# A change to a kernel

A Trainium2 kernel in raw Bass. Each change is traced through the code before it is run; then its result is given, and at the end why.

## The inputs

From the reference program:

~~~python
D_MODEL = 1024
BATCH = 1
SEQ = 256
DEPTH = 1
GRID_W = 64
CTX_LEN = 256
HEAD_DIM = 64
GLA_WIDTH = D_MODEL // 4
RWKV_WIDTH = D_MODEL // 4
SSD_WIDTH = D_MODEL - GLA_WIDTH - RWKV_WIDTH
GLA_HEADS = GLA_WIDTH // HEAD_DIM
GLA_DV = HEAD_DIM
GLA_DK = HEAD_DIM // 2
GLA_KEY_WIDTH = GLA_HEADS * GLA_DK
GLA_GATE_RANK = 16
GLA_GATE_TAU = 16.0
GLA_CHUNK = 16
RWKV_HEADS = RWKV_WIDTH // HEAD_DIM
RWKV_N = HEAD_DIM
RWKV_DECAY_RANK = 32
RWKV_A_RANK = 32
RWKV_GATE_RANK = 64
RWKV_DECAY_SCALE = 0.606531
RWKV_LN_EPS = 64e-5
SSD_HEADS = SSD_WIDTH // HEAD_DIM
SSD_P = HEAD_DIM
SSD_N = 128
SSD_GROUPS = 2
SSD_CONV = 4
SSD_CHUNK = 64
N_EXPERTS = 32
TOP_K = 4
D_FF = D_MODEL
SWIGLU_LIMIT = 7.0
SWIGLU_ALPHA = 1.702
NORM_EPS = 1e-6
GLA_COLS = 2 * GLA_KEY_WIDTH + 2 * GLA_WIDTH + 2 * GLA_GATE_RANK
RWKV_COLS = 3 * RWKV_WIDTH + 2 * RWKV_DECAY_RANK + RWKV_A_RANK + RWKV_GATE_RANK
SSD_XBC = SSD_WIDTH + 2 * SSD_GROUPS * SSD_N
IN_COLS = GLA_COLS + RWKV_COLS + SSD_COLS
~~~

The reference program's inputs, by name, type and shape:

~~~text
x: float32 [1, 256, 1024]
c: float32 [1, 1024]
ctx: float32 [1, 256, 1024]
c_ctx: float32 [1024]
w_ada: float32 [1, 1024, 6144]
b_ada: float32 [1, 6144]
norm1_g: float32 [1, 1024]
norm2_g: float32 [1, 1024]
w_in: float32 [1, 1024, 3280]
gla_gate_w: float32 [1, 2, 16, 128]
gla_gate_b: float32 [1, 2, 128]
gla_norm_g: float32 [1, 4, 64]
rw_mu: float32 [1, 2, 928]
rw_w0: float32 [1, 2, 256]
rw_w2: float32 [1, 2, 32, 256]
rw_a0: float32 [1, 256]
rw_a2: float32 [1, 32, 256]
rw_g2: float32 [1, 64, 256]
rw_kk: float32 [1, 256]
rw_ka: float32 [1, 256]
rw_rk: float32 [1, 4, 64]
rw_lnx_g: float32 [1, 4, 64]
rw_lnx_b: float32 [1, 4, 64]
ssd_conv_w: float32 [1, 4, 1024]
ssd_conv_b: float32 [1, 1024]
ssd_dt_bias: float32 [1, 2, 8]
ssd_a_log: float32 [1, 2, 8]
ssd_d: float32 [1, 8]
ssd_norm_g: float32 [1, 512]
w_out: float32 [1, 1024, 1024]
router_w: float32 [1, 1024, 32]
router_b: float32 [1, 32]
moe_w_gu: float32 [1, 32, 1024, 2048]
moe_b_gu: float32 [1, 32, 2048]
moe_w_down: float32 [1, 32, 1024, 1024]
moe_b_down: float32 [1, 32, 1024]
final_norm_g: float32 [1024]
~~~

## The kernel

This version passes the check below. Parts that the changes do not touch are left out, as marked.

~~~python
from contextlib import ExitStack
import concourse.bass as bass
import numpy as np
from concourse import mybir
from concourse.alu_op_type import AluOpType as ALU
F32 = mybir.dt.float32
I32 = mybir.dt.int32
ACT = mybir.ActivationFunctionType
P = 128
D, L, NT = 1024, 256, 512
KD = D // P
GRID_W = 64
# ... lines 13 to 16 left out
WORDS = 53152
RING = 8
PER = 6
GROUP = 4
# ... lines 21 to 28 left out
C_GBLK = C_DIAG2 + 1
C_IOTA = C_GBLK + 2
C_SMALL = C_IOTA + 1
C_N = C_SMALL + 3
# ... lines 33 to 68 left out
        g, _, before, _ = self.at[name]
# ... lines 70 to 74 left out
        g, value, _, _ = self.at[name]
# ... lines 76 to 79 left out
        g, _, before, _ = self.at[name]
        eng.wait_ge(self.free[g], before + parts)
    def emptied(self, eng, name):
        g, _, _, after = self.at[name]
# ... lines 84 to 86 left out
PROJ = {
# ... lines 88 to 91 left out
    "B": (tile(SSD0 + 1024), tile(SSD0 + 1152)),
    "C": (tile(SSD0 + 1280, True), tile(SSD0 + 1408, True)),
# ... lines 94 to 102 left out
W_GROUPS = [("ll", "gq"), ("gv", "og"), ("B", "C"), ("xs0", "xs1"), ("z0", "z1"), ("rk", "rr"), ("sg", "rv")]
# ... lines 104 to 106 left out
    return sum(n for _, n in ranges_of(g))
# ... lines 108 to 118 left out
ADA_AFTER = {("ll", 0): 1, ("gq", 1): 2, ("gv", 0): 1, ("gv", 1): 1, ("og", 0): 1, ("og", 1): 1, ("B", 1): 1, ("z0", 0): 1,
             ("xs0", 1): 2, ("xs1", 0): 1, ("xs1", 1): 1, ("z0", 1): 1, ("z1", 0): 1, ("z1", 1): 1}
BUSY_ADA = 5
DOUBLINGS = 6
TILE_ORDER = ((0, 1, 2, 3), (1, 0, 3, 2))
def round_table():
# ... lines 125 to 128 left out
    t += [("B", 0, 1), ("C", 1, 1), ("ada1", 4, 1), ("mt1", 4, 1), ("xs0", 0, 1), ("xs1", 1, 1), ("gS", 3, 1), ("z0", 0, 1), ("z1", 1, 1)]
# ... lines 130 to 132 left out
    t += [("st", 1, 1), ("rv", 0, 1), ("rz0", 1, 1), ("rz1", 1, 1), ("ra", 1, 1), ("rkn", 0, 1), ("rg", 1, 1), ("rvt", 0, 1)]
# ... lines 134 to 192 left out
def hybrid_block(nc, a):
    with ExitStack() as ctx:
        sem = lambda name: ctx.enter_context(nc.semaphore(name))
        arena = ctx.enter_context(nc.sbuf_tensor("arena", [P, WORDS], F32))
        ints = ctx.enter_context(nc.sbuf_tensor("ints", [P, 2 * EXTRA + 8], I32))
        PS = ctx.enter_context(nc.psum_tensor("PS", [P, 8, 512], F32))
        class Area:
            def __init__(self, start, end):
                self.at, self.end = start, end
            def take(self, *shape):
                n = int(np.prod(shape))
                ap = arena[:, self.at:self.at + n]
                self.at += n
                assert self.at <= self.end, (self.at, self.end, shape)
                if len(shape) == 2:
                    ap = ap.rearrange("p (a b) -> p a b", a=shape[0])
                if len(shape) == 3:
                    ap = ap.rearrange("p (a b c) -> p a b c", a=shape[0], b=shape[1])
                if len(shape) == 4:
                    ap = ap.rearrange("p (a b c d) -> p a b c d", a=shape[0], b=shape[1], c=shape[2])
                return ap
        keep = Area(0, WORDS)
        C = keep.take(C_N, P)
# ... lines 216 to 218 left out
        w0b, gbb = keep.take(512), keep.take(256)
        dtb, alog, rbb = keep.take(16), keep.take(16), keep.take(E)
        W2A, gwb, g2w = keep.take(512), keep.take(256), keep.take(256)
        dtw_at = keep.at
        dtw, rtw = keep.take(KD, 16), keep.take(KD, E)
        mats = arena[:, mats_at:keep.at]
        dtw_and_next = arena[:, dtw_at:dtw_at + KD * 16 + 16]
        csil = keep.take(KD, 32)
        modrow = keep.take(512)
        mod = keep.take(48, 2)
        A1, A2 = keep.take(KD, 2), keep.take(KD)
        small = keep.take(64)
        muc, dcol = keep.take(8), keep.take(4)
        xT, cat = keep.take(KD, L), keep.take(KD, L)
        slots = [None] * 14
        for s in (2, 3, 4, 5, 0, 1):
            slots[s] = keep.take(2048)
        big0 = keep.at - 4096
        u_area = Area(keep.at, WORDS)
        rT, lowT, sgT = u_area.take(2, L), u_area.take(NT), u_area.take(L)
        kT, vT = u_area.take(2, NT), u_area.take(2, NT)
        after_rwkv_inputs = u_area.at
        KQ, gkc, gvT, gog, lgT = u_area.take(2, L), u_area.take(L), u_area.take(2, NT), u_area.take(2, L), u_area.take(NT)
        sz, xsT, BT, CT = u_area.take(4, L), u_area.take(4, NT), u_area.take(2, NT), u_area.take(2, L)
        scratch0 = u_area.at
        xtok, hT = None, None
        tail = Area(WORDS - 8192, WORDS)
        xtok, hT = tail.take(4, D), tail.take(KD, NT)
        for s in range(2):
            slots[12 + s] = hT.rearrange("p k t -> p (k t)")[:, 2048 * s:2048 * s + 2048]
        sa = Area(scratch0, WORDS - 8192)
        diagR = sa.take(4, P)
        sb_ = Area(scratch0, WORDS - 4096)
        dtk = sb_.take(4, 16)
        adt, wct, cumc = sb_.take(4, 16), sb_.take(2, 16), sb_.take(4, 16)
        dtmp = sb_.take(3, 64)
        ea = sb_.take(16)
        xtk, Btok = sb_.take(4, 512), sb_.take(2, 256)
        xw_at = sb_.at
        xw = sb_.take(2, 2, 512)
        scF, scB = sb_.take(2, 3, P), sb_.take(2, 3, P)
        gs_ = Area(sb_.at, WORDS - 4096)
        Sst = sb_.take(2, 512)
        eD, EI, CI, WD = sb_.take(2, 768), sb_.take(2, 512), sb_.take(2, 512), sb_.take(2, 768)
        xa = Area(xw_at, xw_at + 2048)
        gE, gkt = xa.take(2, 256), xa.take(2, P)
        ssq = arena[:, xw_at:xw_at + 1024].rearrange("p (a b) -> p a b", a=4)
        gkw, gvk = gs_.take(2, 256), gs_.take(4, 256)
        gSt = gs_.take(2, 256)
        gcum, qI = gs_.take(2, L), gs_.take(2, L)
        lv, lk = gs_.take(2, 512), gs_.take(2, 512)
        att = gs_.take(4, 2, L)
        gz = att[:, 0:2].rearrange("p h a b -> p (h a) b")
# ... lines 272 to 288 stand in the diff
        ktmp = [arena[:, big0 + 1024 * i:big0 + 1024 * i + 1024].rearrange("p (a b) -> p a b", a=2) for i in range(2)]
        level_masks = Area(C_LEVEL * P, C_GBLK * P)
        QG = [level_masks.take(4, 2, 64) for _ in range(2)]
        rhop = [ra.take(2, 2, 2, 64) for _ in range(2)]
# ... lines 293 to 299 stand in the diff
        Z = [Z[d].rearrange("p (i o) x k -> p i o x k", i=2) for d in range(2)]
# ... lines 301 to 311 stand in the diff
        assert ra.at <= WORDS
        osq = Z[0].rearrange("p i o x k -> p (i o x k)")[:, 0:512]
        bon_tmp = eb[0].rearrange("p a b c -> p (a b c)")[:, 0:512]
# ... lines 315 to 321 stand in the diff
        bdn, m5r, fgr = bgrow, hg[:, 1].rearrange("p k t -> p (k t)"), hg[:, 0].rearrange("p k t -> p (k t)")
        this_e = ma.take(SLOTS)
        gates, spos = ma.take(2, E), ma.take(2, E)
        wide = ma.take(2, E + 4)
        lgt = wide[:, :, 0:E]
        top8 = ma.take(2, 8)
        ibase = ma.take(E + EXTRA)
        cand, onehot = ma.take(4), ma.take(EXTRA)
        xpos = ma.take(4)
        after = lambda first, n: Area(first.offset, first.offset + n)
        masks = Area(C_TXB * P, C_IOTA * P)
        m5h, glu, lin, sgm = (masks.take(512) for _ in range(4))
        biases = after(w0b, 768)
        act_, selw = biases.take(512), biases.take(2, 2, SLOTS)
        factors = after(W2A, 1024)
        ye, actT = factors.take(512), factors.take(4, 2, SLOTS)
        rows = after(csil, 768)
        SW, sel = rows.take(2, L), rows.take(2, 2 * SLOTS)
        gT = after(rtw, 256).take(L)
        small_masks = after(C[:, C_SMALL, :], 256)
        rt1, rt2 = small_masks.take(2, E), small_masks.take(2, E)
        left = small_masks.take(2, E + 4)
        BD = slice(64, 64 + E)
        r2 = sgm[:, 0:L]
# ... lines 346 to 352 stand in the diff
        free = [sem(f"pair_free{g}") for g in range(5)]
        R = Rounds(round_table(), full, free)
        bank_full = [sem(f"bank_full{g}") for g in range(8)]
        bank_free = [sem(f"bank_free{g}") for g in range(8)]
        Q = Rounds(rwkv_round_table(), bank_full, bank_free)
        named = lambda names: [sem(n) for n in names.split()]
        ident_in = sem("ident_in")
        consts_in, params_in, x_in, mats_in, xT_in = named("consts_in params_in x_in mats_in xT_in")
        late_in = sem("late_in")
        zeroed = sem("zeroed")
        slot_full = {s: sem(f"slot_full{s}") for s in (0, 1, 2, 3, 4, 5, 12, 13)}
        ring_full = [sem(f"ring_full{r}") for r in range(RING + 2)]
        ring_free = [sem(f"ring_free{r}") for r in range(RING + 2)]
        slot_free = {s: sem(f"slot_free{s}") for s in (0, 1, 2, 3, 4, 5, 12, 13)}
        vec_step, act_step, moe_vec = named("vec_step act_step moe_vec")
        pool_step, kk_norm = named("pool_step kk_norm")
        silu_c, squares1, var1, root_ready, diag_ready, mod_ready = named("silu_c squares1 var1 root_ready diag_ready mod_ready")
        conv_init, conv_silu = named("conv_init conv_silu")
        dt_abs, dt_exp, dt_ready, ctx_w, xw_ready = named("dt_abs dt_exp dt_ready ctx_w xw_ready")
        E_ready, w_ready, ssq_ready, sn_std = named("E_ready w_ready ssq_ready sn_std")
        gz_abs, gz_exp, g_ready, gkw_ready, qi_exp, qi_ready = named("gz_abs gz_exp g_ready gkw_ready qi_exp qi_ready")
# ... lines 374 to 380 stand in the diff
        sel_ready, selw_ready, gathered, hg_ready, glu_ready, sig_ready, act_ready = named(
            "sel_ready selw_ready gathered hg_ready glu_ready sig_ready act_ready")
        ye_ready, selT_done, sw_ready, scattered, bias_gated = named("ye_ready selT_done sw_ready scattered bias_gated")
        actT_done, actT_ready, te_ready, extra_pos = named("actT_done actT_ready te_ready extra_pos")
        f_sq, f_var, fg_ready, out_ready, out_done = named("f_sq f_var fg_ready out_ready out_done")
        def pair(name, n=1024):
            g = R.group(name)
            if g == 4:
                return PS[:, 7, 0:min(n, 512)]
            return PS[:, 2 * g:2 * g + 2, :].rearrange("p a b -> p (a b)")[:, 0:n]
        def bank_of(name):
            return PS[:, 2 * R.group(name) + 1, :]
        def o_of(h):
            return h % 2 * 2 + h // 2
        def bank(name, n=512):
            return PS[:, Q.group(name), 0:n]
        def kept(j):
            return slice(PLAIN, SERIES + 1) if j < DOUBLINGS - 2 else slice(PLAIN, SERIES + 1, 2) if j == DOUBLINGS - 2 else slice(SERIES, SERIES + 1)
        def doubled(name, u, j):
            return PS[:, Q.group(name) + u, 0:384].rearrange("p (m x t) -> p m x t", m=2, x=3)[:, :, kept(j), :]
        def banks(name, n):
            b = Q.group(name)
            return PS[:, b:b + 2, 0:n].rearrange("p b (c y) -> p b c y", c=2)
        def small_mask(i, *shape):
            m = C[:, C_SMALL:C_SMALL + 3, :].rearrange("p a b -> p (a b)")[:, 64 * i:64 * i + 64]
            for _ in shape:
                m = m.unsqueeze(1)
            return m.to_broadcast([P, *shape, 64])
        def tile_of(s, d):
            return TILE_ORDER[d][s]
        def tile_cols(s, d):
            return slice(tile_of(s, d) * P, tile_of(s, d) * P + P)
        def lat_cols(s, d):
            return slice((tile_of(s, d) - 2) * P, (tile_of(s, d) - 1) * P)
        def state(d, i):
            return Nv[d][:, d, :, :] if i == 1 else Sh[d][:, i - 2, :, :]
        def chunk_of(i, d):
            return i % 2 if d == 0 else 1 - i % 2
        def Cb(i, n=1):
            return C[:, i:i + n, :].rearrange("p a b -> p (a b)")
        loads = [(s, 2, "ada", 2 * m) for m, s in enumerate((0, 2, 4, 12))]
        def streamed(kind, n):
            return (2 * ((n + 1) % 2), 2, "in", n) if kind == "in" else (4 + n % 2, 1, "ada", n)
        used, n_ada = [], 8
        for g, names in enumerate(W_GROUPS):
            for name in names:
                for j in range(len(PROJ[name])):
                    if name == names[-1] and j == len(PROJ[name]) - 1:
                        used.append(("in", g))
                    for _ in range(ADA_AFTER.get((name, j), 0)):
                        used.append(("ada", n_ada))
                        n_ada += 1
# ... lines 433 to 437 left out
        place, before = {}, {}
# ... lines 439 to 447 left out
            s = place["in", n][0]
            lo = {0: big0, 2: big0 - 8192}[s]
            w = width_of(n)
            return arena[:, lo:lo + KD * w].rearrange("p (k c) -> p k c", k=KD)
        w_in_at = [sum(P * KD * width_of(b) for b in range(g)) for g in range(len(W_GROUPS))]
        gu_k = a["moe_w_gu"][0].rearrange("e (j p i) c -> e j p (i c)", p=P, i=2)
        dn_k = a["moe_w_down"][0].rearrange("e (j p i) c -> e j p (i c)", p=P, i=4)
        def ring_at(m, i, s, past=False):
            q = PER * i + s
            r, used = q % RING, q // RING
            here = isinstance(m, int) and m == AHEAD
            if here and q in (4, 5):
                return RING + q - 4, 0
            if r in (4, 5) and (here or past):
                used -= 1
            return r, m * 3 + used
        def extra_at(j, s):
            return s, j + (E * PER // RING - (1 if s in (4, 5) else 0))
        block = ctx.enter_context(nc.Block())
        @block.sync
        def _(sp):
            def slot_wait(kind, n):
                for s, count in before[kind, n]:
                    sp.wait_ge(slot_free[s], count)
            def load_ada(n):
                s = place["ada", n][0]
                slot_wait("ada", n)
                if n < 8:
                    first = arena[:, slots[s].offset:slots[s].offset + 4096]
                    sp.dma_start(first, a["ada_first"][n // 2].rearrange("p k c -> p (k c)")).then_inc(slot_full[s], 16)
                else:
                    sp.dma_start(slots[s], a["ada_rest"][n - 8]).then_inc(slot_full[s], 16)
            sp.dma_start(prm, a["params"]).then_inc(params_in, 16)
            sp.dma_start(Cb(C_ID), a["consts"][:, 0:P]).then_inc(ident_in, 16)
            for n in (0, 2, 4):
                load_ada(n)
            sp.dma_start(xtok, a["tokens"]).then_inc(x_in, 16)
            load_ada(6)
            sp.dma_start(mats, a["mats"]).then_inc(mats_in, 16)
            sp.dma_start(Cb(1, C_N - 1), a["consts"][:, P:]).then_inc(consts_in, 16)
            for s, _, kind, n in loads[4:]:
                if kind == "in":
                    size = KD * width_of(n)
                    slot_wait("in", n)
                    sp.dma_start(w_in_tile(n).rearrange("p k c -> p (k c)"), a["w_in"][w_in_at[n]:w_in_at[n] + P * size].rearrange("(p x) -> p x", p=P))\
                        .then_inc(slot_full[s], 16)
                elif kind == "ada":
                    load_ada(n)
            sp.dma_start(xT, a["xT"]).then_inc(xT_in, 16)
            def load_slot(r, e, s):
                src = gu_k[bass.ds(e, 1), s, :, :] if s < 4 else dn_k[bass.ds(e, 1), s - 4, :, :]
                sp.dma_start(ring[r], src.rearrange("a p c -> p (a c)")).then_inc(ring_full[r], 16)
            for n in range(4):
                if n == 2:
                    sp.wait_ge(ssq_ready, 1)
                    for q in range(2):
                        load_slot(q, 0, q)
                    sp.wait_ge(rw_in, 8)
# ... lines 506 to 516 stand in the diff
                        load_slot(RING + x, AHEAD * GROUP, 4 + x)
                if used:
                    sp.wait_ge(ring_free[r], used)
                elif r in (4, 5):
                    for x in range(2):
                        sp.wait_ge(slot_free[2 * r - 6 + x], base[2 * r - 6 + x])
                elif r == 6:
                    R.emptied(sp, "n2")
                    sp.wait_ge(h2_scaled, KD)
                    R.arrived(sp, "xk0")
                    R.arrived(sp, "xk1")
                elif r == 7:
                    R.arrived(sp, "hk0")
                    R.arrived(sp, "hk1")
                load_slot(r, q // PER, q % PER)
            def load_group(m, past=False):
                for i in range(GROUP):
                    for s in range(PER):
                        r, used = ring_at(m, i, s, past)
                        if r < RING:
                            sp.wait_ge(ring_free[r], used)
                            load_slot(r, m * GROUP + i, s)
            with sp.Fori(1, AHEAD) as m:
                load_group(m)
            load_group(AHEAD)
            with sp.Fori(AHEAD + 1, E // GROUP) as m:
                load_group(m, True)
            R.emptied(sp, "lst")
            extra = sp.value_load(ints[0:1, 0:1], min_val=0, max_val=EXTRA)
            with sp.If(extra > 0):
                with sp.Fori(0, extra) as j:
                    e = sp.value_load(ints[0:1, bass.ds(j + 8, 1)], min_val=0, max_val=E - 1)
                    for s in range(PER):
                        r, used = extra_at(j, s)
                        sp.wait_ge(ring_free[r], used)
                        load_slot(r, e, s)
            for i in range(2):
                sp.wait_ge(out_ready, i + 1)
                sp.dma_start(a["out"][0, i * P:(i + 1) * P, :], result[:, i, :]).then_inc(out_done, 16)
            sp.wait_ge(out_done, 32)
        @block.gpsimd
        def _(pool):
            pool.memset(csil, 0.0).then_inc(zeroed, 1)
            B = lambda i: pc[:, 88 + i:89 + i]
            steps = [0]
            def run(ins):
                ins.then_inc(pool_step, 1)
                steps[0] += 1
                pool.wait_ge(pool_step, steps[0])
            R.emptied(pool, "gc")
            for i, b in enumerate((P,) + NC_LEVELS):
                nb = L // (2 * b)
                F_ = gcum[:, 0, :].rearrange("p (n h w) -> p n h w", n=nb, h=2)
# ... lines 570 to 579 left out
            R.emptied(pool, "ra")
            R.emptied(pool, "rk")
            R.arrived(pool, "rkn")
            for c in range(2):
                run(pool.tensor_scalar(ktmp[0][:, c, :], ba[:, c, :], -1.0, B(20 + c), ALU.add, ALU.mult))
# ... lines 585 to 590 left out
            for c in range(2):
                run(pool.tensor_scalar(bon[:, c, :], rT[:, c, :], B(22 + c), None, ALU.mult))
            pool.tensor_tensor(bon, bon, kT[:, :, L:NT], ALU.mult).then_inc(rw_pre, 1)
            pool.wait_ge(gla_done, 1)
            def set_hats(s, d):
                pool.wait_ge(rw_in, 2 * s + d + 1)
# ... lines 597 to 600 left out
                pool.tensor_tensor(by_chunk(beh[d]), by_chunk(be[d]), w, ALU.mult).then_inc(hats_ready, 1)
                pool.tensor_tensor(by_chunk(kah[d]), by_chunk(ka[d]), w, ALU.mult).then_inc(hats_ready, 1)
# ... lines 603 to 606 left out
            def set_diag(s, d):
# ... lines 608 to 610 left out
                pool.tensor_tensor(diagW[d], small_mask(S_ID, 2, 2), w, ALU.mult).then_inc(diag_set, 1)
# ... lines 612 to 624 left out
            pool.wait_ge(cat_ready, 1)
# ... lines 626 to 629 left out
        def _(act):
            steps = [0]
            def step(ins):
                ins.then_inc(act_step, 1)
                steps[0] += 1
# ... lines 635 to 642 left out
            act.activation(csil[:, :, 0:2].rearrange("p k s -> p s k"), pc[:, 48:64].rearrange("p (s k) -> p s k", s=2), ACT.Silu)\
               .then_inc(silu_c, 1)
            act.wait_ge(x_in, 16)
            for i in range(4):
                act.activation((cat, xsT)[i // 2].rearrange("p k t -> p (k t)")[:, 1024 * (i % 2):1024 * (i % 2) + 1024], xtok[:, i, :], ACT.Square,
# ... lines 648 to 662 left out
            conv = {"B": (BT, 4, NT), "C": (CT, 6, L), "xs0": (xsT[:, 0:2, :], 0, NT), "xs1": (xsT[:, 2:4, :], 2, NT)}
# ... lines 664 to 681 left out
            act.activation(lowT[0:64, :], lowT[0:64, :], ACT.Tanh).then_inc(rw_tanh, 1)
# ... lines 683 to 714 left out
            conv_start("B")
            level_exp(2)
            conv_start("C")
            level_exp(3)
            conv_end("B")
            conv_end("C")
# ... lines 721 to 741 left out
            for q in range(4):
# ... lines 743 to 751 left out
                if q == 2:
# ... lines 753 to 756 left out
                    R.arrived(act, "ra")
                    for c in range(2):
                        ins = act.activation(ba[:, c, :], pair("ra")[:, 512 * c:512 * c + 512], ACT.Sigmoid,
# ... lines 760 to 762 left out
                    R.drained("ra", ins)
# ... lines 764 to 769 left out
            def decays(s, d):
                name = f"cu{s}{d}"
                Q.arrived(act, name)
                if s:
                    act.wait_ge(rw_in, 2 * (s - 1) + d + 1)
                cu = bank(name).rearrange("p (c x t) -> p x c t", c=2, x=2)
                step(act.activation(eb[d][:, 0, :, :], cu[:, 0, :, :], ACT.Exp))
                step(act.activation(eb[d][:, 1, :, :], cu[:, 0, :, :], ACT.Exp, scale=-1.0))
                Q.drained(name, act.activation(eb[d][:, 2, :, :], cu[:, 1, :, :], ACT.Exp))
# ... lines 779 to 812 left out
            s2 = ssq.rearrange("p a b -> p (a b)")
            inverse_root(s2[:, 512:1024], s2[:, 0:512]).then_inc(sn_std, 1)
# ... lines 815 to 844 left out
            for k in range(KD):
                act.wait_ge(h2_scaled, k + 1)
                act.activation(h2T[:, k, :], h2T[:, k, :], ACT.Identity, bias=mod[:, 24 + k, 0:1]).then_inc(h2_ready, 1)
# ... lines 848 to 870 left out
            def expert(m, i, gathers):
                n = m * GROUP + i
# ... lines 873 to 892 left out
            with act.Fori(0, E // GROUP - 1) as m:
                for i in range(GROUP):
                    expert(m, i, True)
            for i in range(GROUP):
                expert(E // GROUP - 1, i, i < 2)
# ... lines 898 to 924 left out
        def _(dve):
            steps = [0]
            def step(ins):
                ins.then_inc(vec_step, 1)
                steps[0] += 1
# ... lines 930 to 934 left out
            B = lambda i, n=1: pc[:, 88 + i:88 + i + n]
            dve.wait_ge(params_in, 16)
            run(dve.tensor_tensor(muc, B(0, 8), B(8, 8), ALU.add))
# ... lines 938 to 994 left out
            conv = {"B": (BT, 4, NT), "C": (CT, 6, L), "xs0": (xsT[:, 0:2, :], 0, NT), "xs1": (xsT[:, 2:4, :], 2, NT)}
            def convolve(i, name):
# ... lines 997 to 999 left out
                for j in range(2):
                    taps = [(k - 2, B(28 + 8 * k + tile_ + j)) for k in (0, 1, 3)]
                    add_neighbours(dst[:, j, :], pair(name)[:, 512 * j:512 * j + n], n, taps, name, j == 1)
            def shift(name, c, *dsts):
                R.arrived(dve, name)
                for j, (dst, m, n) in enumerate(dsts):
                    src = pair(name)[0:m, 512 * j:512 * j + n]
                    run(dve.tensor_scalar(dst[0:m, :], src, muc[0:m, c + j:c + j + 1], None, ALU.mult))
                    add_neighbours(dst[0:m, :], src, n, [(-1, B(c + j)[0:m, :]), (1, B(8 + c + j)[0:m, :])], name, j == len(dsts) - 1)
# ... lines 1009 to 1012 left out
            shift("ll", 6, (lowT, 96, NT))
# ... lines 1014 to 1049 left out
            convolve(0, "B")
            modulation_row(1)
            convolve(1, "C")
# ... lines 1053 to 1065 left out
            R.drained("gS", dve.tensor_tensor(gSt, pair("gS", 512).rearrange("p (a b) -> p a b", a=2),
                                              Cb(C_GBLK, 2).unsqueeze(1).to_broadcast([P, 2, 256]), ALU.mult))
# ... lines 1068 to 1107 left out
            for q in range(2):
                step(dve.scalar_tensor_tensor(out=gO[:, q, :], in0=gO[:, q, :], scalar=B(72 + q), in1=gsq[:, q, :], op0=ALU.mult, op1=ALU.mult))
            settle()
            R.emptied(dve, "og")
            dve.tensor_tensor(cat[:, 0:2, :], gO, gog, ALU.mult).then_inc(gla_done, 1)
# ... lines 1113 to 1134 left out
                                       CT[:, g:g + 1, :].to_broadcast([P, 2, L]), ALU.mult))
                sf, sbk = scF[:, g].rearrange("p a b -> p (a b)"), scB[:, g].rearrange("p a b -> p (a b)")
                for i, (lo, hi, src, col) in enumerate(((0, 256, sf[:, 0:256], dtk[:, 2, h:h + 1]),
                                                        (256, 384, sf[:, 256:384], dtk[:, 3, h:h + 1]),
                                                        (384, 512, sbk[:, 0:128], dtk[:, 2, 8 + h:9 + h]),
                                                        (512, 768, sbk[:, 128:384], dtk[:, 3, 8 + h:9 + h]))):
                    ins = dve.scalar_tensor_tensor(out=w[:, lo:hi], in0=e[:, lo:hi], scalar=col, in1=src, op0=ALU.mult, op1=ALU.mult)
                    if i < 3:
                        step(ins)
                ins.then_inc(w_ready, 1)
            def gather_heads(q):
                R.arrived(dve, f"yp{q}")
                R.drained(f"yp{q}", dve.scalar_tensor_tensor(out=cat[:, 4 + q, :], in0=xsT[:, q, L:NT], scalar=dcol[:, q:q + 1],
                                                            in1=pair(f"yp{q}", L), op0=ALU.mult, op1=ALU.add))
            dve.wait_ge(conv_silu, 4)
            for q in range(4):
                if q:
                    dve.wait_ge(w_ready, 2 * q)
                exponents(2 * q)
                exponents(2 * q + 1)
                if q:
                    gather_heads(q - 1)
                weights(2 * q)
                weights(2 * q + 1)
                if q < 2:
                    R.arrived(dve, f"rz{q}")
                    ins = dve.tensor_tensor(lw[:, 2 * q:2 * q + 2, :], pair(f"rz{q}").rearrange("p (a b) -> p a b", a=2),
                                            w0b.unsqueeze(1).to_broadcast([P, 2, 512]), ALU.add)
                    R.drained(f"rz{q}", ins)
                if q == 0:
                    for c in range(2):
                        step(dve.tensor_scalar(kk[:, c, :], kT[:, c, :], B(18 + c), None, ALU.mult))
                    settle()
                    dve.tensor_tensor(ktmp[0], kk, kk, ALU.mult).then_inc(kk_sq, 1)
                    run(dve.tensor_copy(ktmp[1], kk))
                if q == 1:
                    shift("rv", 4, (vT[:, 0, :], P, NT), (vT[:, 1, :], P, NT))
                if q == 2:
                    R.arrived(dve, "rkn")
                    R.drained("rkn", dve.tensor_scalar(kk.rearrange("p a b -> p (a b)"), pair("rkn"), 1e-12, None, ALU.add))
                    dve.wait_ge(rz_sig, 1)
                    dve.tensor_scalar(lw, lw, -DECAY, None, ALU.mult).then_inc(lw_ready, 1)
            gather_heads(3)
            R.emptied(dve, "yp3")
            R.emptied(dve, "z0")
            R.emptied(dve, "z1")
            run(dve.tensor_tensor(cat[:, 4:8, :], cat[:, 4:8, :], sz, ALU.mult))
            dve.tensor_tensor(ssq, cat[:, 4:8, :], cat[:, 4:8, :], ALU.mult).then_inc(ssq_ready, 1)
            s2 = ssq.rearrange("p a b -> p (a b)")
            def ssd_variance():
                R.arrived(dve, "sn")
                R.drained("sn", dve.tensor_scalar(s2[:, 0:512], pair("sn", 512), 1.0 / 256, EPS, ALU.mult, ALU.add))
# ... lines 1187 to 1194 stand in the diff
                cols, t = tile_cols(s, d), tile_of(s, d)
                by_chunk = lambda ap: ap.rearrange("p c (q t) -> p c q t", q=2)
                EP, EM, EX = eb[d][:, 0], eb[d][:, 1], eb[d][:, 2]
                Q.emptied(dve, f"cu{s}{d}")
                if s:
                    Q.arrived(dve, f"ak{s - 1}{d}")
                    dve.wait_ge(hats_ready, 4 * (s - 1) + 2 * d + 2)
                if s >= 2:
                    Q.arrived(dve, f"at{s - 2}{d}")
                step(dve.tensor_tensor(AR[d][:, s % 2, :, :, 0, :], by_chunk(kk[:, :, cols]), by_chunk(EX), ALU.mult))
                step(dve.scalar_tensor_tensor(out=be[d], in0=ba[:, :, cols], scalar=-1.0, in1=EM, op0=ALU.mult, op1=ALU.mult))
                if s >= 2:
                    step(dve.tensor_tensor(AR[d][:, s % 2, :, :, 1, :], by_chunk(rT[:, :, lat_cols(s, d)]), by_chunk(EP), ALU.mult))
                at = 63 if d == 0 else 0
                step(dve.tensor_copy(wc[d][:, :, 2 * t:2 * t + 2], EP[:, :, at:at + 65:64]))
                dve.tensor_tensor(ka[d], kT[:, :, cols], EM, ALU.mult).then_inc(rw_in, 1)
            def doubled_out(s, j, d):
                name = f"D{j}{s}{d}"
                Q.arrived(dve, name)
                Q.drained(name, dve.tensor_copy(XT[d][:, s % 2, 0, :, kept(j), :], doubled(name, 0, j)))
            def heads(ap):
                return ap.rearrange("p (b c) t -> p b c t", b=2)
            def mix_matrices(s, d):
                name = f"ab{s}{d}"
                Q.arrived(dve, name)
                if s >= 2:
                    Q.arrived(dve, f"D{DOUBLINGS - 1}{s - 2}{d}")
                y = banks(name, 384)
                step(dve.tensor_tensor(XT[d][:, s % 2, :, :, TURNED, :], y[:, :, :, 0:64], small_mask(strict_t[d], 2, 2), ALU.mult))
                if s >= 2:
                    step(dve.tensor_tensor(heads(mb[d][:, s - 2]), y[:, :, :, 64:128], small_mask(incl[d], 2, 2), ALU.mult))
                Q.drained(name, dve.tensor_tensor(XT[d][:, s % 2, :, :, PLAIN, :], y[:, :, :, 128:192], small_mask(strict[d], 2, 2), ALU.mult))
            def key_matrices(s, d):
                name = f"ak{s}{d}"
                Q.arrived(dve, name)
                if s:
                    Q.arrived(dve, f"bv{s - 1}{d}")
                y = banks(name, 256)
                ins = dve.tensor_tensor(heads(bm[d]), y[:, :, :, 0:64], small_mask(strict_t[d], 2, 2), ALU.mult)
                if s >= 2:
                    step(ins)
                    ins = dve.tensor_tensor(heads(mk[d][:, s - 2]), y[:, :, :, 64:128], small_mask(incl[d], 2, 2), ALU.mult)
                Q.drained(name, ins)
            def transitions_out(s):
                for d in range(2):
                    name = f"mt{s}{d}"
                    Q.arrived(dve, name)
                    dve.wait_ge(diag_set, 2 * s + d + 1)
                    if s:
                        Q.arrived(dve, f"rs{2 * s - 1}{d}")
                    Q.drained(name, dve.tensor_tensor(MT[d], banks(name, 128), diagW[d], ALU.add))
            def states_out(i):
# ... lines 1247 to 1310 left out
            dve.tensor_tensor(osq, flat(oT), flat(oT), ALU.mult).then_inc(squares_ready, 1)
# ... lines 1312 to 1315 left out
            for c in range(2):
                step(dve.tensor_scalar(oT[:, c, :], oT[:, c, :], B(24 + c), B(26 + c), ALU.mult, ALU.add))
# ... lines 1318 to 1320 left out
            dve.tensor_tensor(cat[:, 2:4, :], oT, rgt, ALU.mult).then_inc(cat_ready, 1)
            dve.wait_ge(cat_ready, 1)
            for i in range(2):
                R.arrived(dve, f"w{i}")
                dve.wait_ge(xT_in, 16)
                for j in range(4):
                    k = 4 * i + j
                    ins = dve.scalar_tensor_tensor(out=xT[:, k, :], in0=pair(f"w{i}")[:, L * j:L * j + L], scalar=mod[:, 16 + k, 0:1],
                                                   in1=xT[:, k, :], op0=ALU.mult, op1=ALU.add)
# ... lines 1330 to 1334 left out
                half = flat(xT[:, 4 * i:4 * i + 4, :])
                dve.tensor_tensor(sq2[:, 4 * L * i:4 * L * i + 4 * L], half, half, ALU.mult).then_inc(squares_ready, 1)
# ... lines 1337 to 1339 left out
            for k in range(KD):
                dve.scalar_tensor_tensor(out=h2T[:, k, :], in0=xT[:, k, :], scalar=A2[:, k:k + 1], in1=r2,
# ... lines 1342 to 1370 left out
            slot_ids = C[:, C_IOTA, :][:, 0:SLOTS]
            def select_pair(first):
                for i in range(2):
                    for b in range(2):
                        ins = dve.tensor_scalar(sel[:, i, SLOTS * b:SLOTS * b + SLOTS], slot_ids, spos[:, i, bass.ds(first + b, 1)], None, ALU.is_equal)
# ... lines 1376 to 1378 left out
            lastc = C[:, C_IOTA, :]
# ... lines 1380 to 1405 left out
            def expert(m, i, weighs, selects, closing=None, past=False):
                n = m * GROUP + i
# ... lines 1408 to 1454 left out
            LAST = E // GROUP - 1
            with dve.Fori(0, AHEAD) as m:
                for i in range(GROUP):
                    expert(m, i, True, i % 2 == 1)
            for i in range(GROUP):
                expert(AHEAD, i, True, i % 2 == 1)
            with dve.Fori(AHEAD + 1, LAST) as m:
                for i in range(GROUP):
                    expert(m, i, True, i % 2 == 1, None, True)
            for i in range(GROUP):
                expert(LAST, i, i < GROUP - 1, False, (None, None, overflow_places, overflow_list)[i], True)
# ... lines 1466 to 1483 left out
        def _(pe):
# ... lines 1485 to 1498 left out
            def modulation(n):
# ... lines 1500 to 1504 left out
                for j in range(4):
                    at = slots[s].offset + 512 * j + (2048 * (n % 2) if n < 8 else 0)
                    ins = mm(pair(f"ada{i}")[32 * j:32 * j + 32, 0:512], csil[:, n % 8, :], arena[:, at:at + 512],
# ... lines 1508 to 1554 left out
            for t in range(4):
                ins = mm(pair("dt")[:, 16 * t:16 * t + 16], dt_quarters[:, t * P:t * P + P], C[:, C_IOTA, 80:96])
# ... lines 1557 to 1644 left out
            project_in("B", 0)
            level(0, 0)
            project_in("B", 1, early)
            level(0, 1)
            project_in("B", 1, late)
            project_in("C", 0)
            project_in("C", 1)
# ... lines 1652 to 1759 left out
            def decay_logits(x):
                pe.wait_ge(rw_tanh, 1)
                R.claim(pe, f"rz{x}")
                for t in range(2):
                    ins = mm(pair(f"rz{x}")[:, 512 * t:512 * t + 512], lowT[0:64, (2 * x + t) * P:(2 * x + t + 1) * P], W2A[0:64, :])
# ... lines 1765 to 1786 left out
            R.claim(pe, "ra")
            for c in range(2):
                ins = mm(pair("ra")[:, 512 * c:512 * c + 512], W2A[64:96, c * P:c * P + P], lowT[64:96, :])
            R.filled("ra", ins)
# ... lines 1791 to 1817 left out
            def mix_matrices(s):
                for d in range(2):
                    name, lat = f"ab{s}{d}", s >= 2
                    pe.wait_ge(rw_in, 2 * s + d + 1)
# ... lines 1822 to 1824 left out
                    for c in range(2):
                        for q in range(2):
                            for p in range(2):
                                mv = AR[d][halves(p), s % 2, c, q, 0:2 if lat else 1, :]
                                mm(out[halves(q), p, 192 * c:192 * c + (128 if lat else 64)].rearrange("p (x t) -> p x t", t=64), be[d][halves(p), c, halves(q)], mv)
                        for q in range(2):
                            for p in range(2):
                                ins = mm(out[halves(q), p, 192 * c + 128:192 * c + 192], AR[d][halves(p), s % 2, c, q, 0, :], be[d][halves(p), c, halves(q)])
                    Q.filled(name, ins)
            def key_matrices(s):
                for d in range(2):
# ... lines 1836 to 1838 left out
                    for c in range(2):
                        for q in range(2):
                            for p in range(2):
                                mv = AR[d][halves(p), s % 2, c, q, 0:2 if lat else 1, :]
                                ins = mm(out[halves(q), p, P * c:P * c + (128 if lat else 64)].rearrange("p (x t) -> p x t", t=64), ka[d][halves(p), c, halves(q)], mv)
                    Q.filled(name, ins)
            def tokens(s):
                for d in range(2):
# ... lines 1847 to 1849 left out
                    for x, src in enumerate((beh[d], kah[d])):
# ... lines 1851 to 1870 left out
            def double(s, j, d):
# ... lines 1872 to 1883 left out
                for m in range(2):
# ... lines 1885 to 1888 left out
                    first = TURNED if j < DOUBLINGS - 2 else SERIES
                    for r, u in tiles:
                        x = XT[d][halves(r), s % 2, u, m]
                        ins = mm(out(r, u)[:, m, first:SERIES + 1, :], x[:, PLAIN, :], x[:, first:SERIES + 1, :], start=False, stop=m == 1, skip=True)
# ... lines 1893 to 2025 left out
            def project(i, tiles_k):
                for k in tiles_k:
# ... lines 2028 to 2030 left out
                    w = slots[s].rearrange("p (k c) -> p k c", k=2)[:, k % 2, :]
                    for j in range(4):
                        m = 4 * i + j
                        ins = mm(pair(f"w{i}")[:, L * j:L * j + L], w[:, m * P:m * P + P], cat[:, k, :],
# ... lines 2035 to 2042 left out
            pe.wait_ge(squares_ready, 1)
# ... lines 2044 to 2048 left out
            pe.wait_ge(cat_ready, 1)
# ... lines 2050 to 2058 left out
            def block_squares(i):
                pe.wait_ge(squares_ready, 2 + i)
# ... lines 2061 to 2068 left out
            def residual(t):
                R.claim(pe, f"xk{t}")
                for k in range(KD):
                    ins = mm(pair(f"xk{t}")[:, k * P:k * P + P], xT[:, k, t * P:t * P + P], ident, start=k % 4 == 0, stop=False, skip=True)
                R.filled(f"xk{t}", ins)
            def by_token(t):
                R.claim(pe, f"hk{t}")
                for k in range(KD):
                    ins = pe.transpose(pair(f"hk{t}")[:, k * P:k * P + P], h2T[:, k, t * P:t * P + P], ident)
# ... lines 2078 to 2081 left out
            for k in range(KD):
                pe.wait_ge(h2_ready, k + 1)
                j = k % 4
                ins = mm(pair("rt")[32 * j:32 * j + 32, 0:L], rtw[:, k, :], h2T[:, k, :], start=k < 4, stop=k >= 4, skip=True)
# ... lines 2086 to 2088 left out
            for t in range(2):
                ins = mm(pair("rs")[:, E * t:E * t + E], partial[:, t * P:t * P + P], C[:, C_IOTA, 96:128])
# ... lines 2091 to 2167 left out
            def expert(m, i, gathers, opening=None, closing=None, past=False):
                n = m * GROUP + i
                at = lambda s: ring_at(m, i, s, past)
                first = isinstance(m, int) and n == 0
                def scatter_before():
                    if not first:
# ... lines 2174 to 2177 left out
                if i % 2 == 0:
                    pe.wait_ge(hg_ready, n + (1 if first else 2))
                up(n, at, lambda k: hg[:, i // 2, k, SLOTS * (i % 2):SLOTS * (i % 2) + SLOTS], scatter_before, first)
                if opening:
                    opening()
                if not first:
# ... lines 2184 to 2214 left out
            def gates_by_expert():
                R.claim(pe, "gt")
                pe.wait_ge(mask_ready, 2)
                for t in range(2):
                    mm(pair("gt")[0:96, 0:1], msk3[:, t, :], C[:, C_ONE, 0:1], start=t == 0, stop=t == 1)
# ... lines 2220 to 2224 left out
            def overflow_places():
                keep_warm(12)
                R.claim(pe, "idx")
                R.filled("idx", mm(pair("idx")[0:96, 0:1], C[0:96, C_TX, 0:96], cand[0:96, 0:1]))
            def overflow_list():
# ... lines 2230 to 2232 left out
                mm(pair("lst")[:, 0:1], C[0:96, C_ONE, :], cand[0:96, 0:1])
                mm(pair("lst")[:, 16:32], C[0:96, C_IOTA, 64:65].to_broadcast([96, P]), onehot[0:96, :])
                R.filled("lst", mm(pair("lst")[:, 32:48], C[0:96, C_IOTA, 65:66].to_broadcast([96, P]), onehot[0:96, :]))
# ... lines 2236 to 2241 left out
            LAST = E // GROUP - 1
# ... lines 2243 to 2246 left out
            with pe.Fori(1, AHEAD) as m:
                for i in range(GROUP):
                    expert(m, i, True)
            for i in range(GROUP):
                expert(AHEAD, i, True)
            with pe.Fori(AHEAD + 1, LAST) as m:
                for i in range(GROUP):
                    expert(m, i, True, past=True)
            for i in range(GROUP):
# ... lines 2256 to 2267 left out
def lay_out(inputs):
# ... lines 2269 to 2294 left out
    xT = one["x"].T.reshape(KD, P, L).transpose(1, 0, 2)
    ada = by_rows(w_ada)
    laid = dict(consts=constants(), params=params, mats=mats, tokens=tokens, xT=xT,
# ... lines 2298 to 2317 left out
~~~

## The check

Each version is built for the chip and then run in the instruction-level simulator with its race detector on. The run must end, and the outputs must be finite and agree with the reference within bounds. A version can fail by a data race, a semaphore race, a deadlock, NaN or inf, wrong values, a read of memory that it has not written, or a refusal by the build. The simulator fills memory that was never written with NaN and refuses most reads of bytes that still belong to an earlier tile.

## Change 1, to the kernel above

~~~diff
--- before.py
+++ after.py
@@ -272,17 +272,18 @@
         gzt = att[:, 2:4].rearrange("p h a b -> p (h a) b")
         dt_quarters = gz.rearrange("p a b -> p (a b)")[:, 0:NT]
         gO, gsq = gs_.take(2, L), gs_.take(2, L)
-        RWKV_WORDS = 18464
+        RWKV_WORDS = 14368
         ra = Area(WORDS - RWKV_WORDS, WORDS)
-        early_at = WORDS - RWKV_WORDS - 2 * 4096
+        early_at = WORDS - RWKV_WORDS - 3 * 4096
         assert early_at >= after_rwkv_inputs
         first_blocks = Area(early_at, WORDS - RWKV_WORDS)
-        first_blocks = [first_blocks.take(4096) for _ in range(2)]
+        first_blocks = [first_blocks.take(4096) for _ in range(3)]
         low = Area(big0, big0 + 4096)
         XT = [low.take(2, 4, 192) for _ in range(2)]
         XT = [XT[d].rearrange("p i (u m) (x t) -> p i u m x t", u=2, x=3) for d in range(2)]
         PLAIN, TURNED, SERIES = 0, 1, 2
         bm = [low.take(4, 64) for _ in range(2)]
+        diagW = [low.take(2, 2, 64) for _ in range(2)]
         rp = Area(big0 - 4096, big0)
         lw = rp.take(4, 512)
         kk, ba = rp.take(2, NT), rp.take(2, NT)
@@ -293,7 +294,6 @@
         Sh = [ra.take(6, 2, 64) for _ in range(2)]
         MT = [ra.take(2, 2, 64) for _ in range(2)]
         Nv = [ra.take(2, 2, 64) for _ in range(2)]
-        diagW = [ra.take(2, 2, 64) for _ in range(2)]
         mb = [ra.take(2, 4, 64) for _ in range(2)]
         mk = [ra.take(2, 4, 64) for _ in range(2)]
         Z = [ra.take(8, 2, 64) for _ in range(2)]
@@ -301,11 +301,12 @@
         bt = [ra.take(2, 2, 256) for _ in range(2)]
         AR = [ra.take(4, 2, 128) for _ in range(2)]
         AR = [AR[d].rearrange("p (i c) x (q t) -> p i c q x t", i=2, q=2) for d in range(2)]
-        be = [ra.take(2, P) for _ in range(2)]
-        ka = [ra.take(2, P) for _ in range(2)]
-        beh = [ra.take(2, P) for _ in range(2)]
-        kah = [ra.take(2, P) for _ in range(2)]
-        eb = [ra.take(3, 2, P) for _ in range(2)]
+        over = lambda first, n: Area(first.offset, first.offset + n)
+        eb = [over(x, 768).take(3, 2, P) for x in (w0b, csil)]
+        factors, low_rank = over(W2A, 1024), over(lowT, 768)
+        be, ka = ([factors.take(2, P) for _ in range(2)] for _ in range(2))
+        beh = [low_rank.take(2, P) for _ in range(2)]
+        kah = [low_rank.take(2, P), over(C[:, C_GBLK, :], 256).take(2, P)]
         wc = [ra.take(2, 8) for _ in range(2)]
         Vt = ra.take(4, 256)
         oT, bon, rgt = ra.take(2, L), ra.take(2, L), ra.take(2, L)
@@ -315,7 +316,6 @@
         ma, mb_ = Area(big0 + 4096, early_at), Area(WORDS - RWKV_WORDS, WORDS)
         h2T = mb_.take(KD, L)
         mb_.take(2048)
-        after_cat = mb_.take(4096)
         held = [mb_.take(4096) for _ in range(2)]
         hg = mb_.take(2, KD, 2 * SLOTS)
         h2k, bgrow = ma.take(2, D), ma.take(FF)
@@ -346,7 +346,7 @@
         partial = glu[:, 0:L]
         msk3 = act_[:, 0:192].rearrange("p (a b) -> p a b", a=2)
         sq2 = h2k.rearrange("p a b -> p (a b)")
-        ring_start = first_blocks + [slots[0], after_cat, slots[2], slots[4]] + [xT.rearrange("p k t -> p (k t)"), h2T.rearrange("p k t -> p (k t)")]
+        ring_start = first_blocks + [slots[0], slots[2], slots[4]] + [xT.rearrange("p k t -> p (k t)"), h2T.rearrange("p k t -> p (k t)")]
         ring = [arena[:, ap.offset:ap.offset + 4096] for ap in ring_start] + held
         result = ring[0][:, 0:2 * D].rearrange("p (a b) -> p a b", a=2)
         full = [sem(f"pair_full{g}") for g in range(5)]
@@ -374,7 +374,7 @@
         lv_arg, lv_exp, lk_ready, level_half, gsq_ready, gn_std, gla_done = named("lv_arg lv_exp lk_ready level_half gsq_ready gn_std gla_done")
         rw_tanh, rz_sig, lw_ready, kk_sq, rw_pre, gate_sig = named(
             "rw_tanh rz_sig lw_ready kk_sq rw_pre gate_sig")
-        rw_in, squares_ready, cat_ready = named("rw_in squares_ready cat_ready")
+        rw_in, squares_ready, cat_ready, ssd_done = named("rw_in squares_ready cat_ready ssd_done")
         hats_ready, diag_set, series_set = named("hats_ready diag_set series_set")
         h2_scaled, h2_ready = named("h2_scaled h2_ready")
         rt_max, rt_exp, mask_ready, gates_ready, onehot_ready = named("rt_max rt_exp mask_ready gates_ready onehot_ready")
@@ -506,11 +506,13 @@
                 s = place["out", n][0]
                 slot_wait("out", n)
                 sp.dma_start(slots[s], a["w_out"][n]).then_inc(slot_full[s], 16)
+            sp.wait_ge(ssd_done, 1)
+            load_slot(2, 0, 2)
             sp.wait_ge(cat_ready, 1)
             for x in range(2):
                 sp.dma_start(bgrow[32 * x:32 * x + E, :], a["moe_b_gu"][0, :, FF * x:FF * x + FF]).then_inc(late_in, 16)
             sp.dma_start(bdn[BD, 0:D], a["moe_b_down"][0]).then_inc(late_in, 16)
-            for q in range(2, PER * GROUP):
+            for q in range(3, PER * GROUP):
                 r, used = q % RING, q // RING
                 if q == 4:
                     for x in range(2):
@@ -1187,8 +1189,11 @@
             def ssd_norm():
                 dve.wait_ge(sn_std, 1)
                 for q in range(4):
-                    step(dve.scalar_tensor_tensor(out=cat[:, 4 + q, :], in0=cat[:, 4 + q, :], scalar=B(68 + q),
-                                                  in1=s2[:, 512 + q // 2 * 256:768 + q // 2 * 256], op0=ALU.mult, op1=ALU.mult))
+                    ins = dve.scalar_tensor_tensor(out=cat[:, 4 + q, :], in0=cat[:, 4 + q, :], scalar=B(68 + q),
+                                                   in1=s2[:, 512 + q // 2 * 256:768 + q // 2 * 256], op0=ALU.mult, op1=ALU.mult)
+                    if q < 3:
+                        step(ins)
+                ins.then_inc(ssd_done, 1)
             dve.wait_ge(rw_pre, 1)
             strict_t, strict, incl = (S_LT, S_GT), (S_GT, S_LT), (S_LE, S_GE)
             def scale_by_decays(s, d):
~~~

### Trace

1. The diff, in its order.
- `RWKV_WORDS` goes from 18464 to 14368, `early_at` subtracts 3 * 4096, and `first_blocks` has three entries.
- `diagW` moves from `ra` to the end of `low` (the area at `big0`).
- `be`, `ka`, `beh`, `kah` and `eb` leave `ra`. They are laid over `w0b`, `csil`, `W2A`, `lowT` and the `C_GBLK` columns.
- `after_cat` is removed from `mb_`.
- `ring_start` becomes three first blocks, then `slots[0]`, `slots[2]`, `slots[4]`, `xT`, `h2T`.
- A semaphore `ssd_done` is added.
- The sync queue waits for it, loads ring slot 2, and starts its later loop at q = 3.
- `ssd_norm` puts `ssd_done` on its fourth instruction in place of a `vec_step` increment.

2. Space in `ra`, in words: rhop 1024, Sh 1536, MT 512, Nv 512, mb 1024, mk 1024, Z 2048, bt 2048, AR 2048, wc 32, Vt 1024, and oT, bon, rgt 1536. The sum is 14368, exactly `RWKV_WORDS`, or 57472 bytes. The end is WORDS, so `assert ra.at <= WORDS` holds with equality. What left is diagW 512, the four pairs 2048 and eb 1536, which is 4096.

3. Does `low` still fit? XT takes 2 * 1536 = 3072, bm 512 and diagW 512. That is 4096 of 4096. `early_at` was 53152 - 18464 - 8192 = 26496 and is now 53152 - 14368 - 12288 = 26496. `ma` and its assert are therefore unchanged.

4. `mb_` now starts at 38784. h2T takes 38784 to 40832, the skip runs to 42880, and held takes 42880 to 51072. Before, the start was 34688, after_cat was 38784 to 42880, and held was at the same 42880. `hg` keeps its address, and its size fitted the same remainder before. Ring slot 7 spans 4096 words from h2T, 38784 to 42880, and meets held without overlap.

5. Overlay sizes. eb[0] needs 768: `w0b` 512 plus `gbb` 256. eb[1] needs 768: `csil` 8 * 32 = 256 plus `modrow` 512, which stops before `mod`. be and ka need 1024: `W2A` 512, `gwb` 256, `g2w` 256, which stops before `dtw`. beh[0], beh[1] and kah[0] need 768: `lowT` 512 plus `sgT` 256, which stops before `kT`. kah[1] needs 256, the two GBLK blocks before `C_IOTA`. The generator unpacked into `be, ka` is consumed at once, so rebinding `factors` later is harmless.

6. Can eb[0] overwrite `w0b` while it is read? The reader is the DVE add into `lw` at q < 2. ACT writes `eb` after `Q.arrived(act, name)` for cu00, which is built from the decays `lw`. Those are released by `.then_inc(lw_ready, 1)` at q == 2, after both adds. The PE wait itself is left out, but cu as a function of `lw` needs it. `gbb` belongs to the GLA gate, which is earlier on DVE. No fault shows.

7. Can eb[1] overwrite `csil` or `modrow`? `ADA_AFTER` sums to 16, and with the first 8 pieces that makes all 24. The last follows ("z1", 1), before the rk group. The PE reads of `csil` thus precede cu on the PE queue, and the Trainium skill says matmuls complete in program order. The last transposition of `modrow` is in left-out lines and cannot be placed exactly.

8. be and ka over `W2A`, `gwb`, `g2w`. DVE writes them in `scale_by_decays(0, d)`, after `Q.emptied(dve, f"cu{s}{d}")`. The `W2A` reads are the rz and ra matmuls. `rz` feeds `lw`, and `ra` feeds `ba`, whose consumers precede `rw_pre`, and DVE has `dve.wait_ge(rw_pre, 1)`. `gwb` serves the GLA gate. `g2w`, under ka[1], is read by round "rg" together with `sgT`, under kah[0]. The round table puts "rg" right after "rkn" and before "rvt". The PE lines that issue it are left out. If it precedes cu, the chain cu, ACT, DVE, Pool orders both overwrites. This is the least visible access, and no printed line contradicts the order.

9. beh over `lowT`: Pool writes after `pool.wait_ge(rw_in, 2 * s + d + 1)`, at least 1 for s = 0, d = 0. The `lowT` matmuls are rz and ra, closed by step 8. kah[1] over GBLK: the printed reader is the DVE multiply into `gSt`. Pool has `pool.wait_ge(gla_done, 1)` first, and gla_done is incremented later on DVE. The later owner `masks` runs up to `C_IOTA`, and its use is in the routing and expert phase, after cat_ready.

10. diagW in `low`, at big0 + 3584 to 4096. The preceding owner is input weight group 5 (rk, rr), which goes to slot 0 with 512 columns and fills 4096 words. Pool itself runs `R.emptied(pool, "rk")`, and its product with `rT` needs rr. Both precede its hats and diagonals. `ktmp` ends at big0 + 2048, below diagW. A mid step s = 2 changes nothing in the `diag_set` counts.

11. When does DMA overwrite `low`? `slots[0]` is now ring 3. q = 3 is issued after `sp.wait_ge(cat_ready, 1)` and has used = 0. The matrices in XT, bm and diagW feed oT, and cat_ready sits on the last DVE product of oT. Slots 4 and 5 of the ring keep `slots[2]` and `slots[4]`, so `slot_free[2 * r - 6 + x]` still names 2, 3 and 4, 5. Each of q = 0, 1, 2, 3 is loaded once, and the loop from 3 has no duplicate. The ring_full counts stay 16 per fill.

12. Ring 2 is now 34688 to 38784, loaded before cat_ready. What can still be alive there? `ra` begins at 38784, so no RWKV buffer in it. The scratch there is dtk, xtk, Btok, xw and ssq, depending on the left-out start. The st round finished with xw, and the yp rounds with xtk and the weights, before `gather_heads(3)`. `ssq` lives until `ssd_norm`: PE reads it for sn, ACT rewrites its upper half before `sn_std`, and DVE reads it as `in1` for q = 0 to 3. `ssd_done` is on q = 3. The Trainium skill gives VectorE a strict FIFO queue, and the code releases rw_in on the last of several stepped instructions in the same way. The DMA cannot land under a read.

13. Does the missing `vec_step` hurt? `step` counts at build time, so the expected total also drops by one. cat[:, 7] is read by the output projection on PE, after waits on later DVE instructions. No printed DVE line reads it again, so `settle` need not cover it.

14. Deadlock? SP reaches the ssd_done wait after the w_out loads, which need rw_in 8. ssd_norm waits only for sn_std, which comes from PE sn and ACT. None of them waits for ring 2 or the bias rows. `ssd_done` has one increment and one waiter.

15. The other `ra` buffers shift up, to AR at 48512 to 50560, which reaches into hT (49056 upward). DVE writes AR after `eb` exists. hT is last read by the projections, including rv, and their results come earlier on PE. wc, Vt, oT, bon and rgt keep their addresses. `bon_tmp` follows eb[0] onto `w0b` before cat_ready, and `biases` takes those words in the routing and expert phase.

16. Weighing: every total closes exactly and no counted wait mismatches. The riskiest new access is the ring 2 DMA over `ssq`, closed by `ins.then_inc(ssd_done, 1)`. What remains is the unseen placing of "rg" and of the last `modrow` read, where a data race would be the failure. The forecast is a pass.

Verdict before the run: it passes the check (chance of passing: 77 in 100).

### Result

The version passed the check. It also gave the right result on a Trainium2 chip.

## Why change 1 passed

A near version failed with a data race:

~~~text
RaceCondition: Single-core race (core 0)
WRITE(arena) without proper synchronization with prior op READ(arena) which is PE instruction #652, but this WRITE is only synchronized with PE instructions through #645. The current op is SDMA packets on HWDGE queue of SP (qSPDynamicHW) engines 0,1,2,3,4,5,6,7,8,9,10,11,12,13,14,15 (#37 on engine 0).
Prior Instruction I-3853 :  PE Matmult out=[dt.float32@PS_set+3328:[[4096, 128], [1, 256]]] in=[dt.float32@arena_set+37214:[[53152, 128], [1, 256]], dt.float32@arena_set+256:[[53152, 128], [1, 128]]] start_tensor_calc=True stop_tensor_calc=False tile_size=(128, 128) tile_position=(0, 0) 
[cut]
~~~

From that version to this one:

~~~diff
--- before.py
+++ after.py
@@ -375,5 +375,5 @@
         rw_tanh, rz_sig, lw_ready, kk_sq, rw_pre, gate_sig = named(
             "rw_tanh rz_sig lw_ready kk_sq rw_pre gate_sig")
-        rw_in, squares_ready, cat_ready = named("rw_in squares_ready cat_ready")
+        rw_in, squares_ready, cat_ready, ssd_done = named("rw_in squares_ready cat_ready ssd_done")
         hats_ready, diag_set, series_set = named("hats_ready diag_set series_set")
         h2_scaled, h2_ready = named("h2_scaled h2_ready")
@@ -501,5 +501,5 @@
                 if n == 2:
                     sp.wait_ge(ssq_ready, 1)
-                    for q in range(3):
+                    for q in range(2):
                         load_slot(q, 0, q)
                     sp.wait_ge(rw_in, 8)
@@ -507,4 +507,6 @@
                 slot_wait("out", n)
                 sp.dma_start(slots[s], a["w_out"][n]).then_inc(slot_full[s], 16)
+            sp.wait_ge(ssd_done, 1)
+            load_slot(2, 0, 2)
             sp.wait_ge(cat_ready, 1)
             for x in range(2):
@@ -1188,6 +1190,9 @@
                 dve.wait_ge(sn_std, 1)
                 for q in range(4):
-                    step(dve.scalar_tensor_tensor(out=cat[:, 4 + q, :], in0=cat[:, 4 + q, :], scalar=B(68 + q),
-                                                  in1=s2[:, 512 + q // 2 * 256:768 + q // 2 * 256], op0=ALU.mult, op1=ALU.mult))
+                    ins = dve.scalar_tensor_tensor(out=cat[:, 4 + q, :], in0=cat[:, 4 + q, :], scalar=B(68 + q),
+                                                   in1=s2[:, 512 + q // 2 * 256:768 + q // 2 * 256], op0=ALU.mult, op1=ALU.mult)
+                    if q < 3:
+                        step(ins)
+                ins.then_inc(ssd_done, 1)
             dve.wait_ge(rw_pre, 1)
             strict_t, strict, incl = (S_LT, S_GT), (S_GT, S_LT), (S_LE, S_GE)
~~~

The riskiest place is ring slot 2. It is now the third first block, words 34688 to 38784. In the near version `for q in range(3):` loaded it right after `sp.wait_ge(ssq_ready, 1)`. That semaphore says only that DVE has written `ssq`; PE has yet to read it. The message has an SP DMA writing while synchronized with PE only through #645, against the arena read of PE #652. That matmul reads word 37214, inside slot 2, and starts an accumulation in the second half of PSUM bank 6. It is likely the sn sum reading `ssq`; the message names no buffer.

Here slot 2 waits with `sp.wait_ge(ssd_done, 1)`. DVE increments it on the last `ssd_norm` instruction. Before that, `ssd_variance` has `R.arrived(dve, "sn")`, which covers the PE sum, and `dve.wait_ge(sn_std, 1)` covers ACT. The last DVE read of `s2` is the instruction carrying the increment. Slots 0 and 1 end at 34688, so they may still load after `ssq_ready`.

In the kernel before the change slot 2 was `slots[0]`, loaded only after `cat_ready`. The deciding rule, from the code and the message: where other engines read a buffer, a DMA may overwrite it only after a semaphore that follows the last of those reads.

The trace in hindsight. Step 12 decided it, naming `ssq`, its three engines and `ssd_done`. It left implicit that DVE's wait for sn carries PE's reads to the DMA. One clause of step 8 is false: it says the consumers of `ba` precede `rw_pre`, but `scale_by_decays` reads `ba` after `dve.wait_ge(rw_pre, 1)`. Its conclusion for `W2A` stands, since Pool has `R.emptied(pool, "ra")` before it increments `rw_pre`. Recounted: 14368 words in `ra`, 4096 in `low`, 26496 for `early_at`, 16 extra ada pieces.

Step 12 lists "dtk, xtk, Btok, xw and ssq, depending on the left-out start". If word 37214 is `ssq[:, 2]`, `xw_at` is 36702: `dtk` then lies below slot 2 and `scF` just enters it, both harmless (likely).

Steps 7 and 8 rested on left-out lines for `modrow` and "rg"; step 10 on a left-out width. The pass settles those doubts for the simulated run, and the chip's result was right.

To carry over. When a DMA prefetch is moved into words that a scratch buffer still owns, check that its wait follows the buffer's last reader on every engine; a semaphore that marks the buffer as written, such as `ssq_ready`, does not.
